# A change to a kernel

A Trainium2 kernel in Tile. Each change is traced through the code before it is run; then its result is given, and at the end why.

## The inputs

From the reference program:

~~~python
D_MODEL = 1024
BATCH = 1
SEQ = 256
DEPTH = 2
GRID_W = 64
CTX_LEN = 256
D_CONV = D_MODEL // 4
CONV_K = 3
D_GMLP = D_MODEL // 4
GMLP_GROUPS = 4
GMLP_CHUNK = 128
HEAD_DIM = 64
N_HEADS = D_MODEL // 128
N_KV_HEADS = N_HEADS // 4
Q_PER_KV = N_HEADS // N_KV_HEADS
WINDOW = 128
ATT_BLOCK = 128
ROPE_BASE = 10000.0
N_BRANCH = 3
D_FF_DENSE = ((8 * D_MODEL // 3) + 255) // 256 * 256
N_EXPERTS = 8
TOP_K = 2
D_FF_EXPERT = 7 * D_MODEL // 2
N_DENSE = (DEPTH + 1) // 2
N_MOE = DEPTH // 2
EPS = 1e-6
NEG_INF = -1e30
OFF_CONV = 0
OFF_GMLP = OFF_CONV + 3 * D_CONV
OFF_Q = OFF_GMLP + 2 * D_GMLP
OFF_K = OFF_Q + N_HEADS * HEAD_DIM
OFF_V = OFF_K + N_KV_HEADS * HEAD_DIM
OFF_GATE = OFF_V + N_KV_HEADS * HEAD_DIM
D_IN = OFF_GATE + N_BRANCH * D_MODEL
KV_W = N_KV_HEADS * HEAD_DIM
kernel_name = "hybrid_parallel_conv_gmlp_swa_moe_dit"
_drawn_inputs = setup_inputs
def setup_inputs(seed: int = 0) -> dict:
    key = jax.random.key(seed)
    ks = jax.random.split(key, 24)
    f32 = jnp.float32
    def nrm(k, shape, scale):
        return jax.random.normal(k, shape, f32) * scale
    D = D_MODEL
    return {
        "x": nrm(ks[0], (BATCH, SEQ, D), 1.0),
        "c": nrm(ks[1], (BATCH, D), 1.0),
        "ctx": nrm(ks[2], (BATCH, CTX_LEN, D), 1.0),
        "c_ctx": nrm(ks[3], (D,), 1.0),
        "w_mod": nrm(ks[4], (DEPTH, D, 6 * D), 0.5 * D ** -0.5),
        "b_mod": nrm(ks[5], (DEPTH, 6 * D), 0.01),
        "norm1_g": 1.0 + nrm(ks[6], (DEPTH, D), 0.05),
        "norm2_g": 1.0 + nrm(ks[7], (DEPTH, D), 0.05),
        "w_in": nrm(ks[8], (DEPTH, D, D_IN), D ** -0.5),
        "conv_w": nrm(ks[9], (DEPTH, CONV_K, D_CONV), CONV_K ** -0.5),
        "gmlp_ws": nrm(ks[10], (DEPTH, GMLP_GROUPS, GMLP_CHUNK, GMLP_CHUNK), GMLP_CHUNK ** -0.5),
        "gmlp_b": 1.0 + nrm(ks[11], (DEPTH, GMLP_GROUPS, GMLP_CHUNK), 0.05),
        "attn_sink": nrm(ks[12], (DEPTH, N_HEADS), 0.5),
        "w_br_conv": nrm(ks[13], (DEPTH, D_CONV, D), D_CONV ** -0.5),
        "w_br_gmlp": nrm(ks[14], (DEPTH, D_GMLP, D), D_GMLP ** -0.5),
        "w_br_attn": nrm(ks[15], (DEPTH, N_HEADS * HEAD_DIM, D), (N_HEADS * HEAD_DIM) ** -0.5),
        "w_out": nrm(ks[16], (DEPTH, D, D), D ** -0.5),
        "ffn_w_gu": nrm(ks[17], (N_DENSE, D, 2 * D_FF_DENSE), D ** -0.5),
        "ffn_w_d": nrm(ks[18], (N_DENSE, D_FF_DENSE, D), D_FF_DENSE ** -0.5),
        "moe_router": nrm(ks[19], (N_MOE, D, N_EXPERTS), D ** -0.5),
        "moe_w_gu": nrm(ks[20], (N_MOE, N_EXPERTS, D, 2 * D_FF_EXPERT), D ** -0.5),
        "moe_w_d": nrm(ks[21], (N_MOE, N_EXPERTS, D_FF_EXPERT, D), D_FF_EXPERT ** -0.5),
        "final_norm_g": 1.0 + nrm(ks[22], (D,), 0.05),
    }
def setup_inputs(seed=0):
    import zlib
    import numpy as np
    out = dict(_drawn_inputs(seed))
    spreads = {}
    factors = {'ctx': 11.53, 'gmlp_b': 4.459, 'attn_sink': 50.546}
    for name, (base, spread) in spreads.items():
        noise = np.random.default_rng([zlib.crc32(name.encode()), seed]).standard_normal(out[name].shape)
        drawn = base * np.exp(spread * noise) if base else spread * noise
        out[name] = __import__('jax').numpy.asarray(drawn.astype(out[name].dtype))
    for name, factor in factors.items():
        out[name] = (out[name] * factor).astype(out[name].dtype)
    return out
~~~

## The kernel

This version passes the check below. Parts that the changes do not touch are left out, as marked.

~~~python
import math
from contextlib import ExitStack
import numpy as np
import concourse.bass as bass
import concourse.tile as tile
from concourse import mybir
# ... lines 7 to 12 stand in the diff
OP = mybir.AluOpType
D = 1024
KD = 8
NT = 512
NX = 256
HD = 64
# ... lines 19 to 21 left out
NE = 8
FE = 3584
NS = FE // 512
SLOTS = 192
EPS = 1e-6
# ... lines 27 to 39 left out
CN_W = _o
# ... lines 41 to 44 left out
class Stream:
# ... lines 46 to 49 left out
        self.lead = 1
        self.held = []
    def add_raw(self, pool, tags):
        self.raw_slots += [(pool, t) for t in tags]
    def add_pairs(self, pool, tags):
        self.pair_slots += [(pool, t + "h", t + "l") for t in tags]
    def dma(self):
        while self.n_dma < len(self.chunks) and self.raw_slots:
            c = self.chunks[self.n_dma]
            c.slot = pool, tag = self.raw_slots.pop(0)
            c.raw = pool.tile([128, 2048], F32, name=tag)
            self.nc.sync.dma_start(c.raw[:, :c.cols], c.ap)
            self.n_dma += 1
# ... lines 63 to 77 left out
    def take(self, n=1):
        self.pair_slots += [c.pair for c in self.held]
        self.conv(self.n_take + n)
        got = self.chunks[self.n_take:self.n_take + n]
        self.held = list(got)
        self.n_take += n
        self.conv(self.n_take + self.lead)
        return got if n > 1 else got[0]
    def free(self, c):
        self.held.remove(c)
        self.pair_slots.append(c.pair)
        self.conv(self.n_take + self.lead)
@with_exitstack
def backbone_kernel(ctx, tc, xT, crow, small, const, moe_const, gmw, gmb, modk, modd, wa, wg2, wg4, wo, fgu, fd, mgu, mdn, fing, out):
    nc = tc.nc
    ctx.enter_context(tc.manual_schedule())
    glob = ctx.enter_context(tc.tile_pool(name="glob", bufs=1))
    layer_stack = ExitStack()
    body = layer_stack.enter_context(tc.tile_pool(name="body", bufs=1, side="right"))
    ps = layer_stack.enter_context(tc.tile_pool(name="ps", bufs=1, space=bass.MemoryType.PSUM))
    def psum(tag):
        bufs = {"mm": 3, "sc": 2, "tp": 2, "pv": 1}[tag]
        return ps.tile([128, 512], F32, name=tag, bufs=bufs)
    mm = nc.tensor.matmul
    cst = body.tile([128, CN_W], F32, name="cst")
    idn = glob.tile([128, 128], F32, name="idn")
    sml = glob.tile([128, SM_W], F32, name="sml")
    ones = glob.tile([128, 128], F32, name="ones")
    x = body.tile([128, KD, NT], F32, name="x")
    Hh = body.tile([128, KD, NT], F32R, name="Hh")
    Hl = body.tile([128, KD, NT], F32R, name="Hl")
    modv = glob.tile([128, 2, 2, 48], F32, name="modv")
    mcol = glob.tile([128, 2, 2, 48], F32, name="mcol")
    sq_acc = body.tile([128, NT], F32, name="sq_acc")
    ident = idn
    rot = cst[:, CN["rot"][0]:CN["rot"][1]]
    cos = cst[:, CN["cos"][0]:CN["cos"][1]]
    sin = cst[:, CN["sin"][0]:CN["sin"][1]]
    mask = cst[:, CN["mask"][0]:CN["mask"][1]].rearrange("p (i k) -> p i k", i=2)
    sv = {n: sml[:, a:b] for n, (a, b) in SM.items()}
# ... lines 118 to 135 left out
    mraw = {}
    def mod_load(i):
        if i < len(mod_order):
            l, j = mod_order[i]
            mraw[i] = rawp.tile([128, 2048], F32, name="mraw")
            nc.sync.dma_start(mraw[i], modd[l * 24 + j])
    def mod_piece(n, ts, last):
        l, j = mod_order[n]
        w = mraw[n].rearrange("p (t k) -> p t k", t=2)
        for t in ts:
            for v in range(2 if (l == 0 or j < 8) else 1):
                i = 2 * j + t
                for h in range(2):
                    o = (modv if h else mcol)[:, l, v, i:i + 1]
                    nc.vector.tensor_tensor_reduce(scr(), w[:, t, h * 512:(h + 1) * 512], crows[:, v, h * 512:(h + 1) * 512],
                                                   scale=1.0, scalar=mcol[:, l, v, i:i + 1] if h else 0.0,
# ... lines 152 to 163 left out
        for _ in range(min(n, len(background))):
# ... lines 165 to 168 left out
    def mod_add(l, a, b, nv):
        bm = sv["bmod"].rearrange("p (l i) -> p l i", l=2)
        for v in range(nv):
            nc.vector.tensor_tensor(modv[:, l, v, a * 8:b * 8], modv[:, l, v, a * 8:b * 8], bm[:, l, a * 8:b * 8], op=OP.add)
    def mod_scale(l, i, gname, nv):
        g = sv[gname].rearrange("p (l i) -> p l i", l=2)
        for v in range(nv):
            m = modv[:, l, v, i * 8:(i + 1) * 8]
            nc.vector.scalar_tensor_tensor(m, m, 1.0, g[:, l, :], op0=OP.add, op1=OP.mult)
# ... lines 178 to 180 left out
            nc.vector.tensor_scalar(m, m, 0.5, None, op0=OP.mult)
    def mcolumn(l, v, i, k):
        return modv[:, l, v, i * 8 + k:i * 8 + k + 1]
    st = Stream(nc, chunks)
    rawp = ctx.enter_context(tc.tile_pool(name="rawp", bufs=1))
    st.add_raw(rawp, ("raw0", "raw1"))
# ... lines 187 to 193 stand in the diff
        return glob.tile([128, n], dt, name="tiny", bufs=24)
    def rsqrt(nv, n):
        y, t = tiny(), tiny()
        nc.vector.tensor_scalar(y[:, :n].bitcast(I32), nv.bitcast(I32), -0.5, MAGIC, op0=OP.mult, op1=OP.add)
        for _ in range(3):
            nc.vector.tensor_tensor(t[:, :n], y[:, :n], y[:, :n], op=OP.mult)
            nc.vector.tensor_tensor(t[:, :n], t[:, :n], nv, op=OP.mult)
            nc.vector.scalar_tensor_tensor(y[:, :n], t[:, :n], 1.5, y[:, :n], op0=OP.add, op1=OP.mult)
        return y
    nc.sync.dma_start(sml, small)
    nc.sync.dma_start(idn, const[:, 0:128])
    nc.vector.memset(ones, 1.0)
    mk_stack = ExitStack()
    mkp = mk_stack.enter_context(tc.tile_pool(name="mkp", bufs=1))
    mkt = []
    def load_mk(j):
        mkt.append(mkp.tile([128, 2048], F32, name="mk", bufs=5))
        nc.sync.dma_start(mkt[j], modk[j])
    def square(k, n):
        s = scr()
        dst = sq_acc[:, :n] if k == 0 else s[:, :n]
# ... lines 215 to 218 left out
    def silu(dst, src, t):
        nc.scalar.activation(t, src, AF.Tanh, scale=0.5)
        nc.vector.scalar_tensor_tensor(t, t, 1.0, src, op0=OP.add, op1=OP.mult)
        nc.vector.tensor_scalar(dst, t, 0.5, None, op0=OP.mult)
# ... lines 223 to 232 left out
    for b in range(4):
        pr = psum("mm")
        for j in range(2):
            w = mkt[2 * b + j].rearrange("p (k n) -> p k n", k=4)
            for k in range(4):
                mm(pr[0:2, :], cTv[:, 4 * j + k, :], w[:, k, :], start=(j == 0 and k == 0), stop=(j == 1 and k == 3))
            if 2 * b + j < 3:
# ... lines 240 to 246 stand in the diff
            nc.tensor.transpose(pt[:, 2 * i:2 * i + 2], srow[:, i * 128:(i + 1) * 128], idn[0:2, 0:2])
        ptv = pt[:, 0:8].rearrange("p (i v) -> p i v", v=2)
        o = (8 + 4 * b) % 16
        for v in range(2):
            nc.vector.tensor_copy(modv[:, 0, v, o:o + 4], ptv[:, :, v])
        if b == 0:
            for k in range(KD):
                square(k, NT)
        if b == 1:
            mod_add(0, 1, 2, 2)
            mod_scale(0, 1, "n1g", 2)
            st.conv(1)
    nc.sync.dma_start(cst, const[:, 128:])
    nc.sync.dma_start(crows, bass.AP(tensor=crow.tensor, offset=crow.offset, ap=[[0, 128], [1, 2 * D]]))
    mk_stack.close()
    mod_add(0, 0, 1, 2)
    mod_load(0)
    def crows_silu():
        for h in range(4):
            cr = crows.rearrange("p v k -> p (v k)")[:, h * 512:(h + 1) * 512]
            silu(cr, cr, scr())
    def norm(l, n, ish, isc, h32=None):
        nt = n // 128
        ss = psum("pv")
        for i in range(nt):
            mm(ss[:, i:i + 1], sq_acc[:, i * 128:(i + 1) * 128], ones[:, 0:1], start=True, stop=True)
        v = tiny()
        nc.vector.tensor_scalar(v[:, :nt], ss[:, :nt], -0.5 / D, -0.5 * EPS, op0=OP.mult, op1=OP.add)
        r = rsqrt(v[:, :nt], nt)
        rb = psum("pv")
        for i in range(nt):
            mm(rb[:, i * 128:(i + 1) * 128], r[:, i:i + 1].to_broadcast([128, 128]), ident, start=True, stop=True)
        if ish is None:
            return rb
        ts, hs = {}, {}
# ... lines 282 to 304 left out
    def mixer(l):
        n = NT if l == 0 else NX
        nv = 2 if l == 0 else 1
        ns = n // NX
        rate = 1 if l == 0 else 0
        mix_stack = ExitStack()
        mp = mix_stack.enter_context(tc.tile_pool(name=f"mix{l}", bufs=1))
        mix = mp.tile([128, KD, n], F32, name="mix")
        q = {}
        yh, yl = {}, {}
# ... lines 315 to 323 left out
        def tick(cnt=1):
# ... lines 325 to 328 left out
        def block(c, col, width, nn, acts=None):
# ... lines 330 to 356 left out
        for j in range(2):
            c = st.take()
            for i in range(2):
# ... lines 360 to 363 left out
                if j == 0 and i == 0:
# ... lines 365 to 371 left out
                    pt = psum("tp")
# ... lines 373 to 379 left out
        def att_q(j):
# ... lines 381 to 384 left out
            src = q[t][:, s * NX:(s + 1) * NX]
# ... lines 386 to 404 left out
        def att_b(j):
# ... lines 406 to 408 left out
            mx, nm, den, es = tiny(), tiny(), tiny(), tiny()
            if s == 0:
                p = [scr(), scr()]
                for i in range(2):
                    nc.vector.tensor_tensor_reduce(p[i], u["s"][i], mask[:, i, :], scale=0.125, scalar=-1e30, op0=OP.add, op1=OP.max,
                                                   accum_out=mx[:, i:i + 1])
# ... lines 415 to 418 left out
            else:
# ... lines 420 to 424 left out
                for i in range(2):
                    nc.scalar.activation(p[:, i * NX:(i + 1) * NX], sc[:, i, :], AF.Exp, bias=nm[:, i:i + 1], scale=0.125,
                                         accum_out=den[:, i:i + 1])
# ... lines 428 to 434 left out
        def att_c(j):
# ... lines 436 to 439 left out
            for g in range(nk // 2):
                pt = psum("tp")
# ... lines 442 to 451 left out
        def att_d(j):
# ... lines 453 to 458 left out
            if t not in yh:
                yh[t] = mp.tile([128, n], F32R, name="q", bufs=5)
                yl[t] = mp.tile([128, n], F32R, name="yl", bufs=4)
# ... lines 462 to 480 left out
        for g in range(ns):
            pg = psum("mm")
            for i in range(2):
                o = pg[:, i * NX:(i + 1) * NX]
                ts = slice((2 * g + i) * 128, (2 * g + i + 1) * 128)
# ... lines 486 to 495 left out
            for i in range(2):
                bs = tiny()
# ... lines 498 to 527 left out
        def gate_pass(kb, ah, al, first, ticks):
            for d in range(KD):
# ... lines 530 to 535 left out
                tg = scr()
# ... lines 537 to 539 left out
                if first:
                    nc.vector.scalar_tensor_tensor(mix[:, d, :], tg[:, :n], 1.0, pb[:, :n], op0=OP.add, op1=OP.mult)
                else:
                    nc.vector.scalar_tensor_tensor(tg[:, :n], tg[:, :n], 1.0, pb[:, :n], op0=OP.add, op1=OP.mult)
                    nc.vector.tensor_tensor(mix[:, d, :], mix[:, d, :], tg[:, :n], op=OP.add)
                tick(ticks)
        gate_pass(2, lambda k: ygh[:, k, :], lambda k: ygl[:, k, :], True, 1)
        ych, ycl = [mp.tile([128, 2, n], F32R, name=nm) for nm in ("ybh", "ybl")]
        zt = []
        c = st.take()
        cc = []
        for i in range(2):
            p = block(c, i * 128, 128, n)
            t = scr()
            nc.scalar.copy(t[:, :n], p[:, :n])
            cc.append(t)
            tick()
        c = st.take()
        cw = sv["convw"].rearrange("p (l i j) -> p l i j", l=2, i=2)
# ... lines 559 to 565 stand in the diff
                                    p[:, :n].rearrange("p (s t) -> p s t", t=NX), op=OP.mult)
            t = cc[i][:, :n].rearrange("p (s t) -> p s t", t=NX)
            nc.vector.tensor_scalar(t, z[:, :ns, 0:NX], cw[:, l, i, 0:1], None, op0=OP.mult)
            for jj in range(1, 3):
                nc.vector.scalar_tensor_tensor(t, z[:, :ns, jj:jj + NX], cw[:, l, i, jj:jj + 1], t, op0=OP.mult, op1=OP.add)
            tick()
        c = st.take()
        for i in range(2):
# ... lines 574 to 576 left out
            nc.scalar.copy(ych[:, i, :], t)
            nc.vector.tensor_tensor(ycl[:, i, :], t, ych[:, i, :].bitcast(F32), op=OP.subtract)
            tick()
        gate_pass(2, lambda k: ych[:, k, :], lambda k: ycl[:, k, :], False, 1)
        while fill:
            tick()
        gate_pass(4, lambda k: yh[k][:, :], lambda k: yl[k][:, :], False, 0)
# ... lines 584 to 619 left out
    for hf in range(2):
        ah, al = {}, {}
        for f in range(11):
# ... lines 623 to 640 left out
            nc.scalar.copy(ah[f], t)
            nc.vector.tensor_tensor(al[f], t, ah[f].bitcast(F32), op=OP.subtract)
# ... lines 643 to 647 left out
        for d in range(8):
            c = st.take()
# ... lines 650 to 652 left out
            for s in range(2):
                xs = x[:, d, s * NX:(s + 1) * NX]
                nc.vector.scalar_tensor_tensor(xs, p[:, s * NX:(s + 1) * NX], mcolumn(0, s, 5, d), xs, op0=OP.mult, op1=OP.add)
            if hf == 1:
                square(d, NT)
            if hf == 0 or d < 5:
# ... lines 659 to 664 stand in the diff
    mod_scale(1, 4, "n2g", 1)
    mod_half(1, 2, 1)
    mod_half(1, 5, 1)
# ... lines 668 to 678 stand in the diff
    for k in range(KD):
        mm(pl[0:8, :NX], rt[:, k, :], h32[:, k, :], start=k == 0, stop=k == KD - 1)
    lt = scr()
    nc.scalar.copy(lt[0:8, :NX], pl[0:8, :NX])
    plt = psum("tp")
    for i in range(2):
        nc.tensor.transpose(plt[:, i * 8:i * 8 + 8], lt[0:8, i * 128:(i + 1) * 128], ident[0:8, 0:8])
    lg = mo.tile([128, 16], F32, name="lg")
    nc.vector.tensor_copy(lg, plt[:, 0:16])
    tmh = mo.tile([128, 2, D], F32R, name="tmh")
    tml = mo.tile([128, 2, D], F32R, name="tml")
    for i in range(2):
        for g in range(2):
            p = psum("sc")
            for k in range(4):
                nc.tensor.transpose(p[:, k * 128:(k + 1) * 128], h32[:, 4 * g + k, i * 128:(i + 1) * 128], ident)
            nc.scalar.copy(tmh[:, i, g * 512:(g + 1) * 512], p)
            nc.vector.tensor_tensor(tml[:, i, g * 512:(g + 1) * 512], p, tmh[:, i, g * 512:(g + 1) * 512].bitcast(F32), op=OP.subtract)
    sel = mo.tile([128, 2, 8], F32, name="sel")
    gates = mo.tile([128, 2, 8], F32, name="gates")
    for i in range(2):
# ... lines 700 to 704 left out
        nc.vector.tensor_scalar(sel[:, i, :], slots[:, 0:8], fi[:, 0:1], None, op0=OP.is_equal)
        nc.vector.tensor_scalar(oh, slots[:, 0:8], fi[:, 1:2], None, op0=OP.is_equal)
        nc.vector.tensor_tensor(w[:, 0:1], v8[:, 1:2], v8[:, 0:1], op=OP.subtract)
        nc.scalar.activation(w[:, 1:2], w[:, 0:1], AF.Exp)
        nc.vector.tensor_scalar(w[:, 2:3], w[:, 1:2], 1.0, None, op0=OP.add)
# ... lines 710 to 712 left out
        nc.vector.scalar_tensor_tensor(gates[:, i, :], oh, w[:, 4:5], gates[:, i, :], op0=OP.mult, op1=OP.add)
        nc.vector.tensor_tensor(sel[:, i, :], sel[:, i, :], oh, op=OP.add)
    prk = psum("tp")
    mm(prk[:, 0:8], ltri, sel[:, 0, :], start=True, stop=True)
    mm(prk[:, 8:16], ltri, sel[:, 1, :], start=True, stop=False)
    mm(prk[:, 8:16], ones, sel[:, 0, :], start=False, stop=True)
    mm(prk[:, 16:24], ones, sel[:, 0, :], start=True, stop=False)
    mm(prk[:, 16:24], ones, sel[:, 1, :], start=False, stop=True)
# ... lines 721 to 731 stand in the diff
            p = psum("sc")
            for k in range(4):
                nc.tensor.transpose(p[:, k * 128:(k + 1) * 128], x[:, 4 * g + k, i * 128:(i + 1) * 128], ident)
            nc.scalar.copy(xt[:, i, g * 512:(g + 1) * 512], p)
    g2r = mo.tile([128, D], F32, name="g2r")
    for g in range(2):
        p = psum("mm")
        for k in range(4):
            mm(p[:, k * 128:(k + 1) * 128], mcolumn(1, 0, 5, 4 * g + k).to_broadcast([128, 128]), ident, start=True, stop=True)
# ... lines 741 to 756 stand in the diff
    post, items, pieces = [], [], []
    def run_post():
        while post:
            post.pop(0)()
    def item(bank):
        f = items.pop(0) if items else None
        if f is not None:
            f(bank)
    def piece():
        if pieces:
            pieces.pop(0)()
# ... lines 768 to 774 stand in the diff
        for h, tm in enumerate((tmh, tml)):
            for i in range(2):
                mm(bank[:, h * NX:(h + 1) * NX], tm[:, i, d * 128:(d + 1) * 128], P[:, i, h * 128:h * 128 + NX], start=i == 0, stop=i == 1)
        o = X[e]["x"][:, d].rearrange("p (h t) -> p h t", h=2)
        b = bass.AP(tensor=bank.tensor, offset=bank.offset, ap=[list(bank.ap[0]), [320, 2], [1, SLOTS]])
        if d % 2:
            post.append(lambda: nc.scalar.copy(o, b))
        else:
            post.append(lambda: nc.vector.tensor_copy(o, b))
    def prep_g(e, bank):
        P = X[e]["P"].bitcast(F32)
        for s in range(2):
            for i in range(2):
                mm(bank[:, s:s + 1], P[:, i, s * 128:(s + 1) * 128], gates[:, i, e:e + 1], start=i == 0, stop=i == 1)
        X[e]["g"] = gs = mp.tile([128, 2], F32, name="gs", bufs=2)
        post.append(lambda: nc.vector.tensor_copy(gs, bank[:, 0:2]))
    def prep_t(e, bank):
        P = X[e]["P"].bitcast(F32)
        for s in range(2):
            for i in range(2):
                nc.tensor.transpose(bank[:, s * NX + i * 128:s * NX + (i + 1) * 128], P[:, i, s * 128:(s + 1) * 128], ident)
# ... lines 796 to 828 stand in the diff
    for d in range(KD):
        prep_x(0, d, (PU, PT)[d % 2])
        if d % 2:
            run_post()
    prep_g(0, PU)
    prep_t(0, PT)
# ... lines 835 to 878 stand in the diff
                xh, xl = xe[:, kk, 0:128], xe[:, kk, 256:384]
# ... lines 880 to 976 stand in the diff
            nc.vector.tensor_scalar(P[:, i, :], slots[:, 0:64], float(SLOTS), rank[:, i, e:e + 1], op0=OP.add, op1=OP.is_equal)
        xs = mp.tile([128, KD, 64], F32, name="Xe", bufs=2)
        for d in range(KD):
            for n, (tm, i) in enumerate((tm, i) for tm in (tmh, tml) for i in range(2)):
                mm(PO[:, 0:64], tm[:, i, d * 128:(d + 1) * 128].bitcast(F32), P[:, i, :], start=n == 0, stop=n == 3)
            nc.vector.tensor_copy(xs[:, d, :], PO[:, 0:64])
        for i in range(2):
            mm(PO[0:64, 0:1], P[:, i, :], gates[:, i, e:e + 1], start=i == 0, stop=i == 1)
        gs = mp.tile([128, 2], F32, name="gs", bufs=2)
        nc.vector.tensor_copy(gs[0:64, 0:1], PO[0:64, 0:1])
        for i in range(2):
            nc.tensor.transpose(PT[0:64, i * 128:(i + 1) * 128], P[:, i, :], ident)
        pt = mp.tile([128, NX], F32, name="Pt", bufs=2)
        nc.vector.tensor_copy(pt[0:64, :], PT[0:64, :NX])
        def load(src):
            w = rawp.tile([128, 2048], F32, name="raw0")
            nc.sync.dma_start(w, src)
            return w.rearrange("p (a c) -> p a c", c=512)
        for s in range(NS):
            for g, p in enumerate((PG, PU)):
                for j in range(2):
# ... lines 998 to 1000 left out
            tg = moe_scr("tg", 1)
            nc.scalar.activation(tg[0:64], PG[0:64], AF.Tanh, scale=0.5)
            nc.vector.scalar_tensor_tensor(tg[0:64], tg[0:64], 1.0, PG[0:64], op0=OP.add, op1=OP.mult)
            nc.vector.tensor_tensor(tg[0:64], tg[0:64], PU[0:64], op=OP.mult)
            for k in range(4):
                nc.tensor.transpose(PT[:, k * 64:(k + 1) * 64], tg[0:64, k * 128:(k + 1) * 128], ident[0:64, 0:64])
            h = mp.tile([128, 4, 64], F32, name="hs")
            nc.vector.tensor_copy(h.rearrange("p a b -> p (a b)"), PT[:, 0:256])
            for j in range(2):
                w = load(mdn[e, s, j])
                for f in range(2):
                    for b in range(2):
                        mm(PY[0:64, b, :], h[:, 2 * j + f, :], w[:, 2 * f + b, :], start=s == 0 and j == 0 and f == 0, stop=s == NS - 1 and j == 1 and f == 1)
        y = mp.tile([128, D], F32, name="Yl")
        nc.vector.tensor_scalar(y[0:64], PY[0:64].rearrange("p a b -> p (a b)"), gs[0:64, 0:1], None, op0=OP.mult)
# ... lines 1016 to 1039 stand in the diff
    rot = np.zeros((128, 128), f)
    for b in range(0, 128, 32):
        for i in range(16):
            rot[b + 16 + i, b + i] = -1.0
            rot[b + i, b + 16 + i] = 1.0
    row = np.repeat(np.arange(4), 64).astype(f)
    col = np.tile(np.arange(64), 4).astype(f)
    inv = (f(1.0) / np.power(f(10000.0), np.arange(0, 32, 2, dtype=f) / f(32))).astype(f)
    ar, ac = row[:, None] * inv[None, :], col[:, None] * inv[None, :]
    ang = np.concatenate([ar, ar, ac, ac], axis=-1)
    cos = np.cos(ang).astype(f).T
    sin = np.sin(ang).astype(f).T
    qi, kj = np.arange(NX)[:, None], np.arange(NX)[None, :]
    band = np.where(np.abs(qi - kj) <= 128, f(0.0), f(-1e30)).astype(f)
    mask = np.zeros((128, 2, NT), f)
# ... lines 1055 to 1063 stand in the diff
    def kmaj(w, width):
        K, N = w.shape
        return w.reshape(K // 128, 128, N // width, width).transpose(2, 1, 0, 3).reshape(N // width, 128, K // 128 * width)
    def cols(v):
        return v.reshape(-1, 128).T
    d = {}
    X = np.concatenate([i["x"][0], i["ctx"][0]], axis=0)
    d["xT"] = A(X.T.reshape(8, 128, 512).transpose(1, 0, 2).reshape(128, 4096))
    d["crow"] = A(np.concatenate([i["c"], i["c_ctx"][None, :]], axis=0))
    cT = np.stack([cols(i["c"][0]), cols(i["c_ctx"])], axis=-1).reshape(128, 16)
    cw = i["conv_w"].transpose(0, 2, 1).reshape(2, 2, 128, 3).transpose(2, 0, 1, 3).reshape(128, 12)
    sink = np.broadcast_to(i["attn_sink"].reshape(1, 16), (128, 16))
    router = i["moe_router"][0].reshape(8, 128, 8).transpose(1, 0, 2).reshape(128, 64)
    d["small"] = A(np.concatenate([cT, cols(i["norm1_g"].reshape(-1)), cols(i["norm2_g"].reshape(-1)), cols(i["b_mod"].reshape(-1)),
                                   cw, sink, router], axis=1))
    d["const"], d["moe_const"] = shape_constants()
# ... lines 1080 to 1111 left out
def kernel(**inputs):
# ... lines 1113 to 1117 left out
    for name in _INS:
        a = lay[name]
        arrays[f"in_{name}_dram"] = a
        args.append(nc.dram_tensor(f"in_{name}_dram", a.shape, mybir.dt.from_np(a.dtype), kind="ExternalInput").ap())
    args.append(nc.dram_tensor("out_0_dram", (NX, D), F32, kind="ExternalOutput").ap())
# ... lines 1123 to 1126 left out
~~~

## The check

Each version is built for the chip and then run in the instruction-level simulator with its race detector on. The run must end, and the outputs must be finite and agree with the reference within bounds. A version can fail by a data race, a semaphore race, a deadlock, NaN or inf, wrong values, a read of memory that it has not written, or a refusal by the build. The simulator fills memory that was never written with NaN and refuses most reads of bytes that still belong to an earlier tile. Tile gives a tile its slot at its first write; tiles of one tag take their slots in the order in which the code first writes them, while other ready work may be reordered; a deadlock over slots is found when the kernel is built.

## Change 1, to the kernel above

~~~diff
--- before.py
+++ after.py
@@ -7,6 +7,7 @@
 from concourse._compat import with_exitstack
 F32 = mybir.dt.float32
 F32R = mybir.dt.float32r
+BF16 = mybir.dt.bfloat16
 I32 = mybir.dt.int32
 U32 = mybir.dt.uint32
 AF = mybir.ActivationFunctionType
@@ -187,7 +188,8 @@
     st.add_pairs(rawp, ("w0", "w1"))
     front_stack = ExitStack()
     front = front_stack.enter_context(tc.tile_pool(name="front", bufs=1, side="right"))
-    crows = front.tile([128, 2, D], F32, name="crows")
+    crow_stack = ExitStack()
+    crows = crow_stack.enter_context(tc.tile_pool(name="crows", bufs=1, side="right")).tile([128, 2, D], F32, name="crows")
     def scr(dt=F32):
         return front.tile([128, 512], dt, name="scr", bufs=10)
     def tiny(n=8, dt=F32):
@@ -240,7 +242,7 @@
                 load_mk(5 + 2 * b + j)
             if 2 * b + j in (1, 2):
                 st.dma()
-        srow = front.tile([2, 512], F32, name="srow", bufs=2)
+        srow = mkp.tile([2, 512], F32, name="srow", bufs=2)
         nc.scalar.copy(srow, pr[0:2, :])
         pt = psum("tp")
         for i in range(4):
@@ -559,7 +561,7 @@
         L = NX + 2
         for i in range(2):
             p = block(c, i * 128, 128, n)
-            z = mp.tile([128, 2, L], F32, name="z", bufs=2)
+            z = mp.tile([128, ns, L], F32, name="z", bufs=2)
             nc.vector.memset(z[:, :ns, 0:1], 0.0)
             nc.vector.memset(z[:, :ns, L - 1:L], 0.0)
             nc.vector.tensor_tensor(z[:, :ns, 1:1 + NX], cc[i][:, :n].rearrange("p (s t) -> p s t", t=NX),
@@ -659,6 +661,13 @@
                 bg(1)
     ffn_stack.close()
     bg_until(1000)
+    crow_stack.close()
+    pre = ctx.enter_context(tc.tile_pool(name="pre", bufs=1))
+    st.add_raw(rawp, ("mraw",))
+    st.add_raw(pre, ("raw2", "raw3"))
+    st.add_pairs(pre, ("w2",))
+    st.lead = 2
+    st.dma()
     mod_add(1, 0, 2, 2)
     mod_add(1, 2, 6, 1)
     mod_scale(1, 1, "n1g", 2)
@@ -668,11 +677,10 @@
     norm(1, NT, 0, 1)
     mixer(1)
     mo = ctx.enter_context(tc.tile_pool(name="moe", bufs=1))
-    mst = mo.tile([128, 512], F32, name="mst")
+    mst = mo.tile([128, 256], F32, name="mst")
     nc.sync.dma_start(mst, moe_const)
-    ltri, slots = mst[:, 0:128], mst[:, 128:512]
-    h_stack = ExitStack()
-    h32 = h_stack.enter_context(tc.tile_pool(name="hp", bufs=1, side="right")).tile([128, KD, NX], F32, name="h32")
+    ltri, slots = mst[:, 0:128], mst[:, 128:256]
+    h32 = Hl.bitcast(F32)[:, :, :NX]
     norm(1, NX, 3, 4, h32=h32)
     rt = sv["router"].rearrange("p (k e) -> p k e", k=8)
     pl = psum("mm")
@@ -721,11 +729,22 @@
     rank = mo.tile([128, 2, 8], F32, name="rank")
     nc.vector.tensor_scalar(rank, sel, -4096.0, 4096.0, op0=OP.mult, op1=OP.add)
     nc.vector.tensor_tensor(rank, rank, prk[:, 0:16].rearrange("p (i e) -> p i e", i=2), op=OP.add)
-    cnt = mo.tile([128, 9], I32, name="cnt")
-    most = tiny()
+    cnt = mo.tile([128, 25], I32, name="cnt")
+    most, full, half = tiny(), tiny(), tiny()
     nc.vector.tensor_copy(cnt[:, 0:8], prk[:, 16:24])
+    nc.vector.tensor_scalar(full, prk[:, 16:24], 64.0, None, op0=OP.is_gt)
+    nc.vector.tensor_scalar(half, prk[:, 16:24], 128.0, None, op0=OP.is_gt)
+    nc.vector.tensor_tensor(half, half, full, op=OP.subtract)
+    nc.vector.tensor_scalar(half, half, 1.0, None, op0=OP.add)
+    nc.vector.tensor_copy(cnt[:, 8:16], full)
+    nc.vector.tensor_copy(cnt[:, 16:24], half)
     nc.vector.tensor_reduce(most[:, 0:1], prk[:, 16:24], axis=mybir.AxisListType.X, op=OP.max)
-    nc.vector.tensor_copy(cnt[:, 8:9], most[:, 0:1])
+    nc.vector.tensor_copy(cnt[:, 24:25], most[:, 0:1])
+    rank_h = mo.tile([128, 2, 8], F32, name="rank_h")
+    for i in range(2):
+        nc.vector.scalar_tensor_tensor(rank_h[:, i, :], full, -128.0, rank[:, i, :], op0=OP.mult, op1=OP.add)
+    none = mo.tile([128, 8], BF16, name="none")
+    nc.vector.memset(none, 0.0)
     xt = mo.tile([128, 2, D], F32, name="xt")
     for i in range(2):
         for g in range(2):
@@ -741,16 +760,12 @@
         nc.scalar.copy(g2r[:, g * 512:(g + 1) * 512], p)
     acc = mo.tile([128, 2, D], F32, name="acc")
     nc.gpsimd.memset(acc, 0.0)
-    h_stack.close()
     front_stack.close()
     layer_stack.close()
     mp = ctx.enter_context(tc.tile_pool(name="moe2", bufs=1, side="right", reuse_waits="tile"))
     pm = ctx.enter_context(tc.tile_pool(name="pm", bufs=1, space=bass.MemoryType.PSUM, reuse_waits="tile"))
-    st.add_raw(rawp, ("mraw",))
-    st.add_raw(mp, ("rx", "ry"))
-    st.add_pairs(mp, ("v0", "v1"))
+    st.add_pairs(mp, ("w3",))
     st.lead = 4
-    st.dma()
     PG, PU, PO, PT = [pm.tile([128, 512], F32, name=nm) for nm in ("PG", "PU", "PO", "PT")]
     PY, PYO = [pm.tile([128, 2, 512], F32, name=nm) for nm in ("PY", "PYO")]
     X = {}
@@ -768,7 +783,10 @@
     def prep_p(e, bank=None):
         P = mp.tile([128, 2, 384], F32R, name="P")
         for i in range(2):
-            nc.vector.tensor_scalar(P[:, i, :], slots, rank[:, i, e:e + 1], None, op0=OP.is_equal)
+            wide = P[:, i, :].rearrange("p (a b) -> p a b", b=128)[:, 0:3:2, :]
+            nc.vector.tensor_scalar(wide, slots[:, None, :].to_broadcast([128, 2, 128]), rank[:, i, e:e + 1], None, op0=OP.is_equal)
+            side = P[:, i, 128:256].rearrange("p (a b) -> p a b", a=2)
+            nc.vector.tensor_scalar(side, slots[:, None, 0:64].to_broadcast([128, 2, 64]), rank_h[:, i, e:e + 1], None, op0=OP.is_equal)
         X[e] = dict(P=P, x=mp.tile([128, KD, 2 * SLOTS], F32R, name="Xe", bufs=2))
     def prep_x(e, d, bank):
         P = X[e]["P"]
@@ -796,33 +814,62 @@
         X[e]["T"] = pt = mp.tile([128, 2, NX], F32R, name="Pt", bufs=2)
         post.append(lambda: nc.scalar.copy(pt.rearrange("p a b -> p (a b)"), bank))
     def scale_y(e):
-        def go(nm, p, gs):
+        def go(nm, p, gs, cond):
             X[e][nm] = yh, yl = [mp.tile([128, D], F32R, name=nm + h) for h in "hl"]
-            def work():
-                src = p.rearrange("p a b -> p (a b)")
+            src = p.rearrange("p a b -> p (a b)")
+            with tc.If(cond > 0):
                 nc.scalar.mul(yh, src, gs)
                 nc.vector.scalar_tensor_tensor(yl, src, gs, yh.bitcast(F32), op0=OP.mult, op1=OP.subtract)
-            return work
         gs = X[e]["g"]
-        go("Y", PY, gs[:, 0:1])()
-        work = go("YO", PYO, gs[:, 1:2])
-        with tc.If(over[e] > 128):
-            work()
-    def scatter(e, i, g, bank):
+        go("Y", PY, gs[:, 0:1], full_[e])
+        go("YO", PYO, gs[:, 1:2], half_[e])
+    def scale_last():
+        e = NE - 1
+        gs = X[e]["g"]
+        ts = [moe_scr("to"), moe_scr("to")]
+        for nm, p, j, cond in (("Y", PY, 0, full_[e]), ("YO", PYO, 1, half_[e])):
+            X[e][nm] = yh, yl = [mp.tile([128, D], F32R, name=nm + h) for h in "hl"]
+            with tc.If(cond > 0):
+                for b in range(2):
+                    bs = slice(b * 512, (b + 1) * 512)
+                    nc.vector.scalar_tensor_tensor(ts[b], p[:, b, :], gs[:, j:j + 1], g2r[:, bs], op0=OP.mult, op1=OP.mult)
+                    nc.scalar.copy(yh[:, bs], ts[b])
+                for b in range(2):
+                    bs = slice(b * 512, (b + 1) * 512)
+                    nc.vector.tensor_tensor(yl[:, bs], ts[b], yh[:, bs].bitcast(F32), op=OP.subtract)
+    def residual(i, g):
+        a, r = (v[:, i, g * 512:(g + 1) * 512] for v in (acc, xt))
+        nc.gpsimd.tensor_tensor(a, a, g2r[:, g * 512:(g + 1) * 512], op=OP.mult)
+        nc.vector.tensor_tensor(r, r, a, op=OP.add)
+    def scatter(e, i, g, bank, dst=None):
         pt = X[e]["T"]
         ts, gs = slice(i * 128, (i + 1) * 128), slice(g * 512, (g + 1) * 512)
         def go(first, s, nm, last):
             for n, y in enumerate(X[e][nm]):
                 mm(bank, pt[:, s, ts], y[:, gs], start=first and n == 0, stop=last and n == 1)
-        with tc.If(over[e] > 128) as c:
-            go(True, 1, "YO", False)
-            go(False, 0, "Y", True)
+        with tc.If(full_[e] > 0) as c:
+            with tc.If(half_[e] > 0) as c2:
+                go(True, 1, "YO", False)
+                go(False, 0, "Y", True)
+            with c2.Else():
+                go(True, 0, "Y", True)
         with c.Else():
-            go(True, 0, "Y", True)
-        a = acc[:, i, gs]
+            go(True, 1, "YO", True)
+        a = (acc if dst is None else dst)[:, i, gs]
         post.append(lambda: nc.vector.tensor_tensor(a, a, bank, op=OP.add))
     def idle(bank):
-        mm(bank[:, 0:8], ident, ones[:, 0:8], start=True, stop=True)
+        mm(bank[0:8, 0:8], none, none, start=True, stop=True)
+    def modes(e, full, both, half, bank=None):
+        with tc.If(full_[e] > 0) as c:
+            full()
+            if both is not None:
+                with tc.If(half_[e] > 0) as c2:
+                    both()
+                if bank is not None:
+                    with c2.Else():
+                        idle(bank)
+        with c.Else():
+            half()
     def moe_scr(nm, bufs=2):
         return mp.tile([128, 512], F32, name=nm, bufs=bufs)
     prep_p(0)
@@ -835,44 +882,41 @@
     def turn(src):
         for k in range(4):
             nc.tensor.transpose(PT[:, k * 128:(k + 1) * 128], src[:, k * 128:(k + 1) * 128], ident)
-    def turn_o(src):
+    def turn_o(src, bank):
         for k in range(4):
-            nc.tensor.transpose(PT[:, k * 64:(k + 1) * 64], src[0:64, k * 128:(k + 1) * 128], ident[0:64, 0:64])
-    def turned():
-        hh, hl = [mp.tile([128, 4, 128], F32R, name=nm) for nm in ("hh", "hl")]
-        nc.scalar.copy(hh.rearrange("p a b -> p (a b)"), PT)
-        nc.vector.tensor_tensor(hl.rearrange("p a b -> p (a b)"), PT, hh.rearrange("p a b -> p (a b)").bitcast(F32), op=OP.subtract)
-        return hh, hl
-    def turned_o(e):
-        hs = mp.tile([128, 4, 128], F32R, name="hs")
-        p = PT[:, 0:256].rearrange("p (a b) -> p a b", a=4)
-        with tc.If(over[e] > 128):
+            nc.tensor.transpose(bank[:, k * 64:(k + 1) * 64], src[0:64, k * 128:(k + 1) * 128], ident[0:64, 0:64])
+    def turned(e):
+        hh, hl, hs = [mp.tile([128, 4, 128], F32R, name=nm) for nm in ("hh", "hl", "hs")]
+        def full():
+            nc.scalar.copy(hh.rearrange("p a b -> p (a b)"), PT)
+            nc.vector.tensor_tensor(hl.rearrange("p a b -> p (a b)"), PT, hh.rearrange("p a b -> p (a b)").bitcast(F32), op=OP.subtract)
+        def half(bank):
+            p = bank[:, 0:256].rearrange("p (a b) -> p a b", a=4)
             nc.scalar.copy(hs[:, :, 0:64], p)
             nc.vector.tensor_tensor(hs[:, :, 64:128], p, hs[:, :, 0:64].bitcast(F32), op=OP.subtract)
-        return hs
-    def two_chunks(go, go_o, over, none, bank, more=None, then=None):
+        modes(e, full, None, lambda: half(PT))
+        return hh, hl, hs, half
+    def two_chunks(e, go, go_o, dst, dst_o, bank, more=None, then=None):
         cs = st.take(2)
         run_post()
         piece()
-        go(0, cs[0])
-        with tc.If(over > 128) as c:
-            for j in range(2):
-                go_o(j, cs[j])
-            if more is not None:
-                more()
-        with c.Else():
-            idle(none)
-        if then is not None:
-            then()
-        st.free(cs[0])
-        run_post()
-        go(1, cs[1])
+        for j in range(2):
+            def both():
+                go_o(j, cs[j], dst_o)
+                if j == 0 and more is not None:
+                    more()
+            modes(e, lambda: go(j, cs[j], dst), both, lambda: go_o(j, cs[j], dst), dst_o)
+            if j == 0:
+                if then is not None:
+                    then()
+                st.free(cs[0])
+                run_post()
         item(bank)
     def expert_products(e, p, more=None, then=None):
         xe = X[e]["x"]
         def views(c):
             return [a.rearrange("p (k c) -> p k c", k=4) for a in (c.hi, c.lo)]
-        def go(j, c):
+        def go(j, c, p):
             h, l = views(c)
             for k in range(4):
                 kk = 4 * j + k
@@ -880,97 +924,97 @@
                 mm(p, xh, h[:, k, :], start=kk == 0, stop=False)
                 mm(p, xl, h[:, k, :], start=False, stop=False)
                 mm(p, xh, l[:, k, :], start=False, stop=kk == 7)
-        def go_o(j, c):
+        def go_o(j, c, p):
             for k in range(4):
                 kk = 4 * j + k
                 for n, w in enumerate(views(c)):
-                    mm(PO, xe[:, kk, 128:256], w[:, k, :], start=kk == 0 and n == 0, stop=kk == 7 and n == 1)
-        two_chunks(go, go_o, over[e], PO, PT, more, then)
-    def down(e, s, main, rest):
+                    mm(p, xe[:, kk, 128:256], w[:, k, :], start=kk == 0 and n == 0, stop=kk == 7 and n == 1)
+        two_chunks(e, go, go_o, p, PO, PT, more, then)
+    def down(e, s, h3):
+        hh, hl, hs, _ = h3
         def views(c):
             return [a.rearrange("p (f b c) -> p f b c", f=2, b=2) for a in (c.hi, c.lo)]
-        def go(j, c):
-            hh, hl = main
+        def go(j, c, p):
             h, l = views(c)
             for f in range(2):
                 ff = 2 * j + f
                 for b in range(2):
-                    mm(PY[:, b, :], hh[:, ff, :], h[:, f, b, :], start=s == 0 and ff == 0, stop=False)
-                    mm(PY[:, b, :], hl[:, ff, :], h[:, f, b, :], start=False, stop=False)
-                    mm(PY[:, b, :], hh[:, ff, :], l[:, f, b, :], start=False, stop=s == NS - 1 and ff == 3)
-        def go_o(j, c):
+                    mm(p[:, b, :], hh[:, ff, :], h[:, f, b, :], start=s == 0 and ff == 0, stop=False)
+                    mm(p[:, b, :], hh[:, ff, :], l[:, f, b, :], start=False, stop=False)
+                    mm(p[:, b, :], hl[:, ff, :], h[:, f, b, :], start=False, stop=s == NS - 1 and ff == 3)
+        def go_o(j, c, p):
             for f in range(2):
                 ff = 2 * j + f
                 for n, w in enumerate(views(c)):
                     for b in range(2):
-                        mm(PYO[:, b, :], rest[:, ff, :], w[:, f, b, :], start=s == 0 and ff == 0 and n == 0, stop=s == NS - 1 and ff == 3 and n == 1)
-        two_chunks(go, go_o, over[e], PYO[:, 0], PU)
-    def whole(dst):
-        nc.scalar.copy(dst[0:64], PO[64:128])
-        nc.vector.tensor_tensor(dst[0:64], dst[0:64], PO[0:64], op=OP.add)
+                        mm(PYO[:, b, :], hs[:, ff, :], w[:, f, b, :], start=s == 0 and ff == 0 and n == 0, stop=s == NS - 1 and ff == 3 and n == 1)
+        two_chunks(e, go, go_o, PY, PYO[:, 0], PU)
+    def whole(dst, p):
+        nc.scalar.copy(dst[0:64], p[64:128])
+        nc.vector.tensor_tensor(dst[0:64], dst[0:64], p[0:64], op=OP.add)
     engines = [mybir.EngineType.PE, mybir.EngineType.DVE, mybir.EngineType.Activation, mybir.EngineType.SP]
     def load_count(e, n):
         return nc.values_load(cnt[0:1, e:e + 1], engines=engines[:n], min_val=0, max_val=NX, skip_runtime_bounds_check_because="only compared")
-    over = []
+    full_, half_ = [], []
+    most_ = load_count(24, 4)
     t = None
     for n in range(NE * NS + 1):
         e, s = divmod(n, NS)
         d, ds = divmod(n - 1, NS)
         if s == 0 and e < NE:
-            over.append(load_count(e, 3))
+            full_.append(load_count(8 + e, 3))
+            half_.append(load_count(16 + e, 3))
             items += [None] * 4
             if e > 0:
                 items += [lambda bank, e=e, i=i, g=g: scatter(e - 1, i, g, bank) for i in range(2) for g in range(2)]
             else:
                 items += [None] * 4
-            if e + 1 < NE:
+            if e + 1 == NE:
+                items += [None] * 3 + [lambda bank, i=i, g=g: residual(i, g) for i in range(2) for g in range(2)]
+            else:
                 items += [None, lambda bank, e=e: prep_p(e + 1)]
                 items += [lambda bank, e=e, k=k: prep_x(e + 1, k, bank) for k in range(KD)]
                 items += [lambda bank, e=e: prep_g(e + 1, bank), lambda bank, e=e: prep_t(e + 1, bank)]
                 items += [None]
         got = {}
         if n > 0:
-            turn(t[0])
-            post.append(lambda: got.setdefault("m", turned()))
+            modes(d, lambda: turn(t[0]), None, lambda: turn_o(t[1], PT))
+            post.append(lambda: got.setdefault("h", turned(d)))
         def more():
-            turn_o(t[1])
+            turn_o(t[1], PG)
         def rest():
-            got.setdefault("o", turned_o(d))
+            if s == 0 or e == NE:
+                modes(d, lambda: None, more, lambda: idle(PT), PT)
+            modes(d, lambda: None, lambda: got["h"][3](PG), lambda: None)
         if e < NE:
             expert_products(e, PG)
             tg, to, uo = moe_scr("tg", 1), moe_scr("to"), moe_scr("uo", 1)
-            nc.scalar.activation(tg, PG, AF.Tanh, scale=0.5)
-            nc.vector.scalar_tensor_tensor(tg, tg, 1.0, PG, op0=OP.add, op1=OP.mult)
-            with tc.If(over[e] > 128):
-                whole(uo)
-                nc.scalar.activation(to[0:64], uo[0:64], AF.Tanh, scale=0.5)
-                nc.vector.scalar_tensor_tensor(to[0:64], to[0:64], 1.0, uo[0:64], op0=OP.add, op1=OP.mult)
-        if n > 0 and s == 0:
-            run_post()
-            with tc.If(over[d] > 128) as c:
-                more()
-            with c.Else():
-                idle(PT)
-            post.append(rest)
+            def full():
+                nc.scalar.activation(tg, PG, AF.Tanh, scale=0.5)
+                nc.vector.scalar_tensor_tensor(tg, tg, 1.0, PG, op0=OP.add, op1=OP.mult)
+            modes(e, full, lambda: whole(uo, PO), lambda: whole(uo, PG))
+            def gate():
+                with tc.If(half_[e] > 0):
+                    nc.scalar.activation(to[0:64], uo[0:64], AF.Tanh, scale=0.5)
+                    nc.vector.scalar_tensor_tensor(to[0:64], to[0:64], 1.0, uo[0:64], op0=OP.add, op1=OP.mult)
+            post.append(gate)
         if e < NE:
-            expert_products(e, PU, more if s else None, rest if s else None)
-            nc.vector.tensor_tensor(tg, tg, PU, op=OP.mult)
-            with tc.If(over[e] > 128):
-                whole(uo)
+            expert_products(e, PU, more if s else None, rest if n else None)
+            def last(u):
+                whole(uo, u)
                 nc.vector.tensor_tensor(to[0:64], to[0:64], uo[0:64], op=OP.mult)
+            modes(e, lambda: nc.vector.tensor_tensor(tg, tg, PU, op=OP.mult), lambda: last(PO), lambda: last(PU))
         else:
             run_post()
+            rest()
         if n > 0:
-            down(d, ds, got["m"], got["o"])
-            if ds == NS - 1:
+            down(d, ds, got["h"])
+            if ds == NS - 1 and e < NE:
                 pieces.append(lambda d=d: scale_y(d))
         t = (tg, to)
-    while pieces:
-        piece()
-    for i in range(2):
-        for g in range(2):
-            scatter(NE - 1, i, g, (PU, PT, PG, PO)[2 * i + g])
-    run_post()
+    finr = rawp.tile([128, 2048], F32, name="raw1")[:, :D]
+    nc.sync.dma_start(finr, bass.AP(tensor=fing.tensor, offset=fing.offset, ap=[[0, 128], [1, D]]))
+    scale_last()
     def spill(e):
         P = mp.tile([128, 2, 64], F32, name="P")
         for i in range(2):
@@ -1016,24 +1060,36 @@
         for i in range(2):
             for g in range(2):
                 mm(PO, pt[0:64, i * 128:(i + 1) * 128], y[0:64, g * 512:(g + 1) * 512], start=True, stop=True)
-                a = acc[:, i, g * 512:(g + 1) * 512]
-                nc.vector.tensor_tensor(a, a, PO, op=OP.add)
-    with tc.If(load_count(NE, 4) > SLOTS):
+                r = xt[:, i, g * 512:(g + 1) * 512]
+                t = moe_scr("to")
+                nc.vector.tensor_tensor(t, g2r[:, g * 512:(g + 1) * 512], PO, op=OP.mult)
+                nc.vector.tensor_tensor(r, r, t, op=OP.add)
+    with tc.If(most_ > SLOTS):
         for e in range(NE):
             with tc.If(load_count(e, 4) > SLOTS):
                 spill(e)
-    finr = mp.tile([128, D], F32, name="Yh")
-    nc.sync.dma_start(finr, bass.AP(tensor=fing.tensor, offset=fing.offset, ap=[[0, 128], [1, D]]))
+    for g in range(2):
+        for i in range(2):
+            scatter(NE - 1, i, g, (PU, PT, PG, PO)[2 * i + g], xt)
+        run_post()
+    ss = tiny()
+    for g in range(2):
+        for i in range(2):
+            nc.scalar.activation(acc[:, i, g * 512:(g + 1) * 512], xt[:, i, g * 512:(g + 1) * 512], AF.Square, accum_out=ss[:, 2 * g + i:2 * g + i + 1])
+    v = tiny()
+    nc.vector.tensor_tensor(v[:, 0:2], ss[:, 0:2], ss[:, 2:4], op=OP.add)
+    nc.vector.tensor_scalar(v[:, 0:2], v[:, 0:2], -0.5 / D, -0.5 * EPS, op0=OP.mult, op1=OP.add)
+    r = rsqrt(v[:, 0:2], 2)
     for i in range(2):
-        xi, ai = xt[:, i, :], acc[:, i, :]
-        nc.vector.tensor_tensor(ai, ai, g2r, op=OP.mult)
-        nc.vector.tensor_tensor(xi, xi, ai, op=OP.add)
-        ss = tiny()
-        nc.scalar.activation(ai, xi, AF.Square, accum_out=ss[:, 0:1])
-        nc.vector.tensor_scalar(ss[:, 1:2], ss[:, 0:1], -0.5 / D, -0.5 * EPS, op0=OP.mult, op1=OP.add)
-        r = rsqrt(ss[:, 1:2], 1)
-        nc.vector.scalar_tensor_tensor(ai, xi, r[:, 0:1], finr, op0=OP.mult, op1=OP.mult)
-        nc.sync.dma_start(out[i * 128:(i + 1) * 128, :], ai)
+        for g in range(2):
+            cs = slice(g * 512, (g + 1) * 512)
+            o = acc[:, i, cs]
+            if i and g:
+                nc.gpsimd.tensor_scalar(o, xt[:, i, cs], r[:, i:i + 1], None, op0=OP.mult)
+                nc.gpsimd.tensor_tensor(o, o, finr[:, cs], op=OP.mult)
+            else:
+                nc.vector.scalar_tensor_tensor(o, xt[:, i, cs], r[:, i:i + 1], finr[:, cs], op0=OP.mult, op1=OP.mult)
+            nc.sync.dma_start(out[i * 128:(i + 1) * 128, cs], o)
 def shape_constants():
     f = np.float32
     ident = np.eye(128, dtype=f)
@@ -1055,9 +1111,7 @@
     mask[:, :, :NX] = band.reshape(2, 128, NX).transpose(1, 0, 2)
     const = np.concatenate([ident, rot, np.concatenate([cos, cos], 0), np.concatenate([sin, sin], 0), mask.reshape(128, -1)], axis=1)
     ltri = np.triu(np.ones((128, 128), f), 1)
-    slots = np.arange(SLOTS, dtype=f)
-    slots = np.concatenate([slots, slots[128:], slots[:128]])
-    moe = np.concatenate([ltri, np.broadcast_to(slots[None, :], (128, 384))], axis=1)
+    moe = np.concatenate([ltri, np.broadcast_to(np.arange(128, dtype=f)[None, :], (128, 128))], axis=1)
     return np.ascontiguousarray(const), np.ascontiguousarray(moe)
 def layouts(i):
     A = np.ascontiguousarray
~~~

### Trace

**Step 1. Hunks in order.**
- The `BF16` name is added.
- `crows` leaves `front` for its own right-side pool under `crow_stack`.
- `srow` moves to `mkp`.
- `z` becomes `[128, ns, L]`.
- After `bg_until(1000)`, `crows` closes and pool `pre` opens with raw2, raw3, w2h and w2l. The stream gets `mraw` and lead 2.
- `mst` shrinks to 256 columns, and `h32` becomes a view of `Hl`.
- `cnt` grows to 25 columns. `full`, `half`, `rank_h` and the bf16 tile `none` appear.
- `h_stack` goes, and the stream's late slots become w3h and w3l.
- `prep_p` fills P in two pieces.
- `scale_y`, the new `scale_last`, `scatter` and `modes` choose among three cases; `residual` is added and `idle` now uses `none`.
- `turn_o`, `two_chunks`, `whole` and the inner functions of `turned`, the products and `down` take a bank argument.
- The main loop reads two flags per expert.
- The tail is reordered: `finr` in raw1, `scale_last()`, the spill, the last scatter, then the final norm by halves.
- `slots` in the constants becomes arange(128).

**Step 2. Front pools.** Is the right side closed in stack order? `crows` is opened after `front`, and `crow_stack.close()` comes before `front_stack.close()`, so it is. The visible readers of `crows` are `crows_silu` and the background modulation work, whose rest `bg_until(1000)` runs before the close. `srow` is used inside the `b` loop, before `mk_stack.close()`. `z` is only indexed `:ns`.

**Step 3. Space while the router runs.**
- Body: cst is 128+256+256+1024 = 1664 floats, or 6656 B. x, Hh and Hl take 49152 and sq_acc 2048, giving 57856.
- `scr`: 20480.
- glob, visible tiles: 512+512+944+768+768+768 = 4272.
- rawp: seven 8192-byte tiles, 57344, taking w0 and w1 pairs as full size.
- pre: 32768.
- mo, visible: 1024+8192·2+8192+4096+8192, with under 600 of small tiles, about 38450.

The sum is about 211170 against about 212800. It fits by the visible tiles; left-out tiles cannot be counted.

**Step 4. Space in moe2.** The left side keeps 4272+57344+32768+38450 = 132834. moe2 holds w3 16384, P 3072, Xe 24576, Pt 4096, four Y tiles 16384, tg/to/uo 8192, hh/hl/hs 6144 and gs 64, which is 78912. The total of 211746 is again under about 212800.

**Step 5. `h32` over `Hl`.** Its readers are the router matmul and the transposes into `tmh` and `tml`. Both precede `layer_stack.close()`. The writes inside `norm` are left out, so whether that branch also writes `Hl` is not shown.

**Step 6. Flags and slots, with numbers.**
- Count 50: full 0, half 0−0+1 = 1.
- Count 100: full 1, half 0−1+1 = 0.
- Count 150: full 1, half 1−1+1 = 1.

`rank_h` subtracts 128 only if full, so columns 128:192 and 192:256 of P match ranks 0..63 in the first case and 128..191 in the third. `wide` takes blocks 0 and 2 of 128, which are slots 0..127. The old layout was 0..127, 128..191, 128..191, 0..127, so the third case reproduces it. The unselected rank of at least 4096 never matches.

**Step 7. Mode paths.** For count 50, `go_o(j, cs[j], PG)` writes hi rows 0:64 and lo rows 64:128, and `whole(uo, PG)` adds them. `turn_o(t[1], PT)` then fills `hs`, PYO is accumulated, and `scatter` uses only `YO` with `go(True, 1, "YO", True)`. For count 100 PYO is idle and `YO` is not read. For count 150 the extra rows use PO, then PG as the transpose bank. At n = 1 the PG contents have already been used by `full()` and `whole` before `more()` is called in the PU products. The flags agree between writer and reader.

**Step 8. `idle`.** `none` is bf16, written by memset before use, and its 8x8 product lands in an fp32 bank at partitions 0:8. Legal operands; the product is zero.

**Step 9. The last scaling.** `scale_last` allocates `[mp.tile([128, D], F32R, name=nm + h) for h in "hl"]`. For `nm = "Y"` the tags are `Yh` and `Yl`, one slot each, since the pool has `bufs=1` and no override. If expert 7 has more than 64 tokens, `yl` is written there, and its reader is `scatter(NE - 1, ...)`: `for n, y in enumerate(X[e][nm])`.

**Step 10. What stands between?** The spill now runs before that scatter. Its unchanged code has `y = mp.tile([128, D], F32, name="Yl")`, written by `nc.vector.tensor_scalar(y[0:64], ...)`. This is the same tag and the same single slot. Does a runtime condition save it? `with tc.If(most_ > SLOTS)` is a runtime branch; its instructions are still built, and slots are assigned at the build.

**Step 11. Following the slot.** Order of first writes on `Yl`: expert 6 through `scale_y`, expert 7 through `scale_last`, then `y` of spill(0). The spill's write needs expert 7's tile released. That release depends on all its accessors, including the PE reads in the four scatters after the spill block. Those PE instructions follow the spill's PE instructions, and one of these reads `y`: `mm(PO, pt[0:64, ...], y[0:64, ...])`. So `y` waits for the scatter, and the scatter stands behind a block that needs `y`. A cycle.

In the earlier order the last scatter and `run_post()` came before the spill, so expert 7's `Yl` was free by then. That order is what the change removed.

**Step 12. Could reordering open the cycle?** The kernel enters `tc.manual_schedule()`, and an `If` is a discrete unit. The scatter also adds into `xt`, which the spill writes (`r = xt[...]`), so the final adds on `xt` are ordered after the spill too. Nothing printed lets the scatter pass it.

**Step 13. Other spill tags.** `Pt` has two slots. X[7]["T"] holds one until the late scatter, and the other can serve the spills in turn only if the allocator takes any free slot. `hs`, `P`, `Xe` and `gs` of expert 7 have their last readers in `down`, the prep items or `scale_last`, all before the spill. `raw1` for `finr` is distinct from the spill's `raw0`.

**Step 14. Final norm.** Squares go to `ss` columns 2g+i; adding 0:2 to 2:4 pairs both halves of each row block. GpSimd works only on SBUF there. `residual` is queued behind expert 6's scatters and completes `xt` before the tail.

**Step 15. Weighing.** The single `Yl` slot, wanted by the spill between expert 7's write and its late read, is met on every schedule and independently of the token counts. The space margins are thin but visibly fit. The forecast is a slot deadlock found by the build.

Verdict before the run: it deadlocks (chance of passing: 8 in 100).

### Result

The version deadlocked.

~~~text
DeadlockException: Deadlock detected!
Tile Pt_24939 (needed by I-24881, BassTileConditionalBlock from kernel.py::1067) is waiting for a slot of tag 'Pt' (without tag= or offset=, a tile's tag is its name) of pool 'moe2' (bufs=2); only 1 of that tag's slots is held (by Pt_22775), but this control-flow block can't start until as many are free as its body uses.
If the tiles on a line above must be live at the same time, raise bufs= for their tag or give some of them another tag.
  line 1177, in kernel: with tile.TileContext(nc) as tc:
~~~

## Trying a fix

The conditional block from line 1067, which `with tc.If(most_ > SLOTS):` opens, needs tag `Pt` of pool `moe2`. Its eight `spill` bodies each write a `Pt` tile, so it claims both of the `bufs=2` slots before it starts. `Pt_22775` holds one: it must be expert 7's `X[e]["T"]`, whose last reader is `scatter(NE - 1, ...)`. The change put that scatter after the block. Step 13 left `Pt` open on one free slot; the message shows that the block wants two. The single `Yl` slot of step 11 has the same overlap. A repair must end expert 7's reads before the block. Restoring that order cures both tags; raising `bufs` would spend thin space, and renaming `Pt` alone would leave `Yl`.

~~~diff
--- before.py
+++ after.py
@@ -1065,12 +1065,12 @@
                 nc.vector.tensor_tensor(t, g2r[:, g * 512:(g + 1) * 512], PO, op=OP.mult)
                 nc.vector.tensor_tensor(r, r, t, op=OP.add)
+    for g in range(2):
+        for i in range(2):
+            scatter(NE - 1, i, g, (PU, PT, PG, PO)[2 * i + g], xt)
+        run_post()
     with tc.If(most_ > SLOTS):
         for e in range(NE):
             with tc.If(load_count(e, 4) > SLOTS):
                 spill(e)
-    for g in range(2):
-        for i in range(2):
-            scatter(NE - 1, i, g, (PU, PT, PG, PO)[2 * i + g], xt)
-        run_post()
     ss = tiny()
     for g in range(2):
~~~

Expert 7's `Pt`, `Yh` and `Yl` now have their last readers before the spill block, so its slots can come free. No tile or byte is added. Both parts only add scaled terms into `xt`, so swapping them changes at most rounding, and `scale_last()` has read PY before the spill overwrites it. What remains is a second fault, hidden so far because the build stopped here, in left-out lines or in the new branches. Chance of passing: 82 in 100.

The patched version was refused by the build.

~~~text
DOES NOT COMPILE: [INTERNAL_ERROR] [NCC_INLA001] Unhandled exception with message: === BIR verification failed ===
Reason: Instruction output is consumed by FP32r matmult I-332 but is not rounded to FP32r
Instruction: I-8271
Opcode: Activation
Instruction Source: (Activation: I-8271)Source Kernel "kernel:"File "kernel.py",line 292
Output index: 0
Argument AP:
Access Pattern: [[4096,128],[1,256]]
Offset: 0
Memory Location: {Hl_72}@SB<0,210912>(128x16384)#Internal DebugInfo: <Hl_72||[128, 8, 512]>
[cut]
~~~

### A second try, on top of the first

The slot deadlock is gone: the build now reaches the BIR verifier, which refuses a fault that the deadlock hid. The tail is cut. Activation I-8271, at line 292 among the left-out lines, writes `Hl_72` unrounded with rows of 256, which fits `h32 = Hl.bitcast(F32)[:, :, :NX]` inside `norm`. The verifier names FP32r matmul I-332 as a consumer of that location, so `Hl` may not also take plain float32. Change 1 set this off when it dropped the separate `h32`. Rounding the write would lower the precision of the router's input. A repair needs 8·256·4 = 8192 bytes of plain F32. `acc`, also 2·1024·4 = 8192, is unused until its memset, which follows the last printed reader of `h32`. The other printed `bitcast(F32)` views are only read.

~~~diff
--- before.py
+++ after.py
@@ -681,5 +681,6 @@
     nc.sync.dma_start(mst, moe_const)
     ltri, slots = mst[:, 0:128], mst[:, 128:256]
-    h32 = Hl.bitcast(F32)[:, :, :NX]
+    acc = mo.tile([128, 2, D], F32, name="acc")
+    h32 = acc.rearrange("p i c -> p (i c)").rearrange("p (k n) -> p k n", k=KD)
     norm(1, NX, 3, 4, h32=h32)
     rt = sv["router"].rearrange("p (k e) -> p k e", k=8)
@@ -759,5 +760,4 @@
             mm(p[:, k * 128:(k + 1) * 128], mcolumn(1, 0, 5, 4 * g + k).to_broadcast([128, 128]), ident, start=True, stop=True)
         nc.scalar.copy(g2r[:, g * 512:(g + 1) * 512], p)
-    acc = mo.tile([128, 2, D], F32, name="acc")
     nc.gpsimd.memset(acc, 0.0)
     front_stack.close()
~~~

The Activation now writes a plain F32 tile that no printed FP32r matmul reads, so the refusal should go. `acc` already stood in `mo` before `layer_stack.close()`, so the peak total stays the same. Tile makes the memset wait for the matmul and transposes that read `h32`. The view is contiguous. The remaining risk is a further refusal after this one, or wrong values in the mode branches, which have not yet been run. Chance of passing: 80 in 100.

The patched version passed the check.

The patched version passed in the simulator and was not run on a chip. The patch cures both faults: the first run ends the deadlock, and the second accepts `h32` in `acc`. It gives up two parts of the change: the last scatter behind the spill, and `h32` as a view of `Hl`. The first try said that a repair "must end expert 7's reads before the block"; that is too strong, since the message also offers more `bufs` or another tag. `Yl` is mended by the same move, but no run tested it alone. Which left-out instruction fills `h32` is inferred from the message.

## Why change 1 failed

Two rules decide the runs. A control-flow block cannot start until as many slots of a tag are free as its body uses for tiles first written in it, so a tile of that tag that the block does not use and that is read after it counts against it. In the first kernel the same `Pt` line was harmless, because the last scatters and their `run_post()` came ahead of the spill.

The second rule comes from the build: an Activation output in a tile that an FP32r matmul consumes must be rounded to FP32r. The refused write was made through a plain float32 view of that memory. By its number, matmul I-332 comes before the write I-8271, and the two are judged together all the same, so the order in time and the readers' being done do not help. The first kernel was protected by `h_stack`, which gave `h32` an F32 tile of its own.

On a chip. The build stops while the instructions are being ordered, so no program exists and nothing reaches a chip.

The trace in hindsight. The forecast was right. Steps 10 to 12 found the decisive reordering, but through `Yl`; the message names `Pt`.

Step 13 left the reported tag in doubt: "the other can serve the spills in turn only if the allocator takes any free slot". One free slot is not enough, which settles that doubt. The step also places the last reader of `Xe` among "`down`, the prep items or `scale_last`"; it is `expert_products`. Step 14 says that `residual` "completes `xt` before the tail"; expert 7's part is added to `xt` only in the tail.

Step 15 rests the deadlock on "The single `Yl` slot". A stop at `Yl` alone was not run, and the patched version no longer has that clash.

Step 5 asked when the view `h32` is read and whether `norm` also writes `Hl`, but not in which type the view is written. That was the second fault, and the second message settles it against the view.

To carry over. When a use of a tile is moved behind a conditional block, list every tag of the tiles first written in the block's body and check that as many slots as those tiles use are free before it starts. A tile still read after the block keeps its slot, so one spare slot may not be enough. When a tile's memory is borrowed through a bitcast, check the type of each write as well as the lifetimes.
